# Two transformer layers with attention, squared-ReLU MLPs and gated projections

A Trainium2 kernel in Tile, and a series of changes to it. Each change is traced through the code, then its result is given.

The kernel streams weights as chunks: SyncE loads `raw`, ScalarE copies it to an F32R `hi`, VectorE subtracts to get `lo`, and TensorE multiplies both parts into PSUM. `Program.run` walks the chunks and advances generators that evacuate and post-process finished banks, so the Python order fixes the order in which instructions are handed to Tile. In `mlp`, single outputs share the bank `acc[0]`, while half of the down projection is formed from seven products per pair of `h` tiles, kept in `acc[1]` to `acc[7]` over 32 steps. `finish` combines the seven sums, transposes them on TensorE, adds them into `x` and spawns the next normalisation. Tile supplies the semaphores and gives each tag its slots in the order of first writes.

## The inputs

The reference program's inputs, by name, type and shape:

~~~text
x: float32 [1, 256, 2048]
p: float32 [2, 1, 256, 256]
a_w_in: float32 [1, 2048, 9216]
a_w_out: float32 [1, 1024, 2048]
b_w_qg: float32 [1, 2048, 2096]
b_w_out: float32 [1, 2048, 2048]
kv_norm_g: float32 [2048]
w_kv_shared: float32 [2048, 3072]
cmp_pe_k: float32 [32, 128]
cmp_w1_k: float32 [4096, 256]
cmp_w2_k: float32 [256, 128]
cmp_pe_v: float32 [32, 128]
cmp_w1_v: float32 [4096, 256]
cmp_w2_v: float32 [256, 128]
attn_norm_g: float32 [2, 2048]
mlp_norm_g: float32 [2, 2048]
mlp_w1: float32 [2, 2048, 8192]
mlp_w2: float32 [2, 8192, 2048]
ple_norm_g: float32 [2, 2048]
ple_w_gate: float32 [2, 2048, 2048]
ple_w_proj: float32 [2, 256, 2048]
final_norm_g: float32 [2048]
~~~

## The kernel

This version passes the check below. Parts that the changes do not touch are left out, as marked.

~~~python
import math
from contextlib import ExitStack
import numpy as np
import concourse.bass as bass
import concourse.tile as tile
from concourse import mybir
from concourse._compat import with_exitstack
F32 = mybir.dt.float32
F32R = mybir.dt.float32r
AF = mybir.ActivationFunctionType
ALU = mybir.AluOpType
P = 128
D = 2048
T = 256
KT = D // P
DH = 128
EPS = 1e-6
SCALE = DH ** -0.5
NEG = -1e30
TINY = 1e-20
HA = 8
NGA = 3
HB = 16
GB = 4
NFB = 4
CH = 1024
ROPE_SWAP = [(j + 16) % 32 for j in range(32)]
WARM_UP = 7
DMA_AHEAD = 7
DMA_AHEAD_LATER = 10
R7_BUFS = 2
SPLIT_AHEAD = 3
RAW_BUFS, HI_BUFS, LO_BUFS = 4, 6, 5
G_ATTN, G_MLP, G_PLE, G_KV, G_FIN = 0, 2, 4, 6, 7
def f32(ap):
    return ap.bitcast(F32)
class Program:
    def __init__(self):
        self.steps, self.active, self.waiting, self.after = [], [], [], []
    def op(self, fn):
        self.steps.append((None, fn))
    def chunk(self, src, fn, kind="w"):
        self.steps.append(((src, kind), fn))
    def collect(self, fn):
        kept, self.steps = self.steps, []
        fn()
        got, self.steps = self.steps, kept
        return got
    def advance(self):
        started, self.waiting = self.waiting, []
        going = []
        for g in self.active + started:
            try:
                (self.after if next(g) == "tensor" else going).append(g)
            except StopIteration:
                pass
        self.active = going
    def finish_tensor(self):
        after, self.after = self.after, []
        for g in after:
            self.begin(g)
# ... lines 62 to 68 left out
    def begin(self, g):
        try:
            next(g)
            self.active.append(g)
        except StopIteration:
            pass
    def spawn(self, g):
        next(g)
        self.waiting.append(g)
    def run(self, load, copy, sub):
        units = [u for u, _ in self.steps if u is not None]
        raw, hi, lo = {}, {}, {}
        loaded = at = copied = subbed = 0
        held = {"w": 0, "A": 0}
        for unit, fn in self.steps:
            if unit is None:
                g = fn()
                if g is not None:
                    self.begin(g)
                continue
            starting = at < KT // 2
            if starting:
                self.advance()
            ahead = max(0, min(SPLIT_AHEAD, at - KT // 2 + 2))
            far = at + (DMA_AHEAD if at < 100 else DMA_AHEAD_LATER)
            while loaded < len(units) and loaded <= far:
                src, kind = units[loaded]
                if kind in held:
                    if held[kind] >= {"w": RAW_BUFS, "A": R7_BUFS}[kind]:
                        break
                    held[kind] += 1
                raw[loaded] = load(loaded, src, kind)
                loaded += 1
            def subtract():
                nonlocal subbed
                kind = units[subbed][1]
                lo[subbed] = sub(subbed, raw.pop(subbed), hi[subbed], kind)
                if kind in "wB":
                    held[kind.replace("B", "A")] -= 1
                subbed += 1
            while copied < loaded and copied <= at + ahead + (ahead > 0):
                kind = units[copied][1]
                if kind in "BC":
                    before = max(n for n in range(copied) if units[n][1] == "DB"["BC".index(kind)])
                    while subbed <= before:
                        subtract()
                hi[copied] = copy(copied, raw[copied], kind)
                copied += 1
            while subbed < copied and subbed <= at + ahead:
                subtract()
            if not starting:
                self.advance()
            self.waiting += fn(hi.pop(at), lo.pop(at)) or []
            self.finish_tensor()
            at += 1
        self.until(lambda: not self.active and not self.waiting)
@with_exitstack
def kernel_body(ctx: ExitStack, tc: tile.TileContext, a: dict, out: bass.AP):
# ... lines 127 to 129 left out
    const = ctx.enter_context(tc.tile_pool(name="const", bufs=1))
    xpool = ctx.enter_context(tc.tile_pool(name="x", bufs=1))
    stat = ctx.enter_context(tc.tile_pool(name="stat", bufs=2))
    tmp = ctx.enter_context(tc.tile_pool(name="tmp", bufs=2))
    xap = ctx.enter_context(tc.tile_pool(name="xa", bufs=KT))
    wpool = ctx.enter_context(tc.tile_pool(name="w", bufs=4))
    pspool = ctx.enter_context(tc.tile_pool(name="ps", bufs=1, space=bass.MemoryType.PSUM))
    cur = {}
    def open_pool(key):
        es = ExitStack()
        cur[key] = es.enter_context(tc.tile_pool(name=key, reuse_waits="tile", bufs=1))
        cur[key + "/es"] = es
    def close_pool(key):
        cur.pop(key)
        cur.pop(key + "/es").close()
    def bank():
        return pspool.tile([P, 512], F32, tag="mm", name="mm", bufs=4)
    def banks2():
        return pspool.tile([P, 2, 512], F32, tag="at", name="at", bufs=2)
    gains = const.tile([P, 8, KT], F32, name="gains")
    xp = [xpool.tile([P, 2 * T], F32, name=f"x{j}") for j in range(KT // 2)]
    x = [xp[k // 2][:, k % 2 * T:(k % 2 + 1) * T] for k in range(KT)]
    ones = const.tile([P, P], F32, name="ones")
# ... lines 153 to 155 left out
    ident = const.tile([P, P], F32, name="ident")
    ropeC = const.tile([32, T], F32, name="ropeC")
    ropeS = const.tile([32, T], F32, name="ropeS")
    pair = const.tile([P, 64], F32, name="pair")
    warm = const.tile([P, 1], F32, name="warm")
    nc.scalar.copy(warm, ones[:, :1])
    def load_x(j):
        nc.sync.dma_start(xp[j], a["xT"][:, j * 2 * T:(j + 1) * 2 * T])
    seven = {}
    def load(n, src, kind):
        if kind == "A":
            t = cur["h"].tile([P, 2 * CH], F32, tag="r7", name="r7", bufs=R7_BUFS)
            for i in range(2):
                nc.sync.dma_start(t[:, i * CH:(i + 1) * CH], src[i])
            seven["load"] = t
            return t
        if kind != "w":
            return seven["load"]
        t = wpool.tile([P, CH], F32, tag="raw", name="raw", bufs=RAW_BUFS)
        for c in pieces(n):
            nc.sync.dma_start(t[:, c], src[:, c])
        if n < KT // 2 - 1:
            load_x(n + 1)
        return t
    def pieces(n):
        return [slice(0, CH // 2), slice(CH // 2, CH)] if n == 0 else [slice(0, CH)]
    def part_of(t, kind):
        if kind == "A":
            return t[:, 512:1536]
        if kind == "D":
            return t[:, 1536:]
        return seven["T"]
    def copy(n, t, kind):
        hi = wpool.tile([P, CH], F32R, tag="hi", name="whi", bufs=HI_BUFS)
        if kind != "w":
            src = part_of(t, kind)
            nc.scalar.copy(hi[:, :src.shape[1]], src)
            return hi
        for c in pieces(n):
            nc.scalar.copy(hi[:, c], t[:, c])
        return hi
    def sub(n, t, hi, kind):
        lo = wpool.tile([P, CH], F32R, tag="lo", name="wlo", bufs=LO_BUFS)
        if kind != "w":
            src = part_of(t, kind)
            w = src.shape[1]
            nc.vector.tensor_sub(lo[:, :w], src, f32(hi)[:, :w])
            if kind == "D":
                s = seven["T"] = cur["h"].tile([P, CH], F32, tag="T", name="T", bufs=1)
                b11_22 = t.rearrange("p (a b c) -> p a b c", a=2, b=2)[:, :, 1, :]
                nc.vector.tensor_add(s.rearrange("p (a c) -> p a c", a=2), b11_22,
                                     t[:, None, :512].to_broadcast([P, 2, 512]))
            if kind == "B":
                s = seven["T"]
                nc.vector.tensor_add(s[:, :512], s[:, :512], t[:, 1536:])
                nc.vector.tensor_add(s[:, 512:], s[:, :512], t[:, CH:1536])
            return lo
        for c in pieces(n):
            nc.vector.tensor_sub(lo[:, c], t[:, c], f32(hi)[:, c])
        return lo
    class Norm:
        def __init__(self):
            self.acc, self.n, self.done, self.r = None, 0, 0, None
        def square(self, k, eng=None):
            s = stat.tile([P, T], F32, tag="acc", name="acc") if self.n == 0 else \
                tmp.tile([P, T], F32, tag="sq", name="sq", bufs=3)
# ... lines 222 to 229 left out
        def add(self, s, eng=None):
            if s is not self.acc:
                (eng or nc.vector).tensor_add(self.acc, self.acc, s)
            self.done += 1
        def column(self, parts):
            ps = banks2()[:, 0, :] if parity[0] else bank()
            for j in range(2):
# ... lines 237 to 240 left out
        def root(self, ps):
            self.v, self.z = (stat.tile([P, 2], F32, tag=n, name=n) for n in ("sv", "sz"))
            nc.vector.tensor_scalar(self.v, ps[:, :2], 1.0 / D, EPS, op0=ALU.mult, op1=ALU.add)
            nc.scalar.activation(self.z, self.v, AF.Sqrt)
        def invert(self):
            v, z = self.v, self.z
            y, r = (stat.tile([P, 2], F32, tag=n, name=n) for n in ("sy", "col"))
# ... lines 248 to 251 left out
            self.diag = stat.tile([P, T], F32, tag="diag", name="diag", bufs=1)
# ... lines 253 to 255 left out
        def spread(self, ps):
            nc.tensor.matmul(ps[:, 128:128 + T], ones, self.diag, start=True, stop=True)
            return ps[:, 128:128 + T]
        def factor(self, roped=False):
# ... lines 260 to 270 left out
            r = stat.tile([P, T], F32, tag="sr", name="sr", bufs=1)
            nc.scalar.copy(r, rp)
            if roped:
                yield
                self.rc = stat.tile([P, T], F32, tag="rc", name="rc", bufs=1)
                self.rs = stat.tile([32, T], F32, tag="rs", name="rs", bufs=1)
# ... lines 277 to 281 left out
        def rb(self):
            return self.r
    def split_hi(k, gi):
        t = xap.tile([P, 2 * T], F32R, tag="xa", name="xa")
        nc.scalar.activation(t[:, :T], x[k], AF.Identity, scale=gains[:, gi, k:k + 1])
        return t
    def split_lo(t, k, gi):
        nc.vector.scalar_tensor_tensor(t[:, T:], x[k], gains[:, gi, k:k + 1], f32(t[:, :T]),
                                       op0=ALU.mult, op1=ALU.subtract)
    def split_x(k, gi, to):
        t = split_hi(k, gi)
        yield
        split_lo(t, k, gi)
        to[k] = t
    def renorm(k, gi, to, norm):
        t = split_hi(k, gi)
        s = norm.square(k)
        yield
        split_lo(t, k, gi)
        to[k] = t
        norm.add(s)
    def have(acts, k):
        prog.until(lambda: acts[k] is not None)
        return acts[k]
    def mm_tile(ps, hi, lo, col, rhs, first, last):
        nc.tensor.matmul(ps, hi[:, col:col + P], rhs, start=first, stop=False)
        nc.tensor.matmul(ps[:, :T], lo[:, col:col + P], rhs[:, :T], start=False, stop=last)
    def sum_halves(ps):
        s = tmp.tile([P, T], F32, tag="es", name="es", bufs=4)
        nc.scalar.copy(s, ps[:, :T])
        t = tmp.tile([P, T], F32, tag="et", name="et", bufs=7)
        nc.vector.tensor_add(t, ps[:, T:], s)
        return t
    parity = [0]
    def four_banks():
        parity[0] ^= 1
        if parity[0]:
            return [bank() for _ in range(4)]
        return [p[:, i, :] for p in (banks2(), banks2()) for i in range(2)]
    def delayed(g, n):
        for _ in range(n):
            yield
        yield from g
    def quad(src, nk, acts, done, hooks=None, single_ring=False, late=False):
        st = []
        for c in range(nk // 2):
            def step(hi, lo, c=c):
                if c == 0:
                    st.extend([bank() for _ in range(4)] if single_ring else four_banks())
                for i in range(2):
                    have(acts, 2 * c + i)
                for f in range(4):
                    for i in range(2):
                        k = 2 * c + i
                        mm_tile(st[f], hi, lo, i * 512 + f * P, acts[k], k == 0, k == nk - 1)
                if c < nk // 2 - 1:
                    return []
                return [delayed(done(f, st[f]), f // 2 if late else 0) for f in range(4)]
            prog.chunk(src(c), step)
            for fn in (hooks or {}).get(c, ()):
                prog.op(fn)
    def single(src, acts, done, mid=(), ring=bank, one_half=False):
        st = []
        for c in range(2):
            def step(hi, lo, c=c):
                if c == 0:
                    st.append(ring())
                for i in range(8):
                    k = 8 * c + i
                    if one_half:
                        xg, ps = have(acts, k), st[0][:, :T]
                        wh, wl = hi[:, i * P:(i + 1) * P], lo[:, i * P:(i + 1) * P]
                        nc.tensor.matmul(ps, wh, xg[:, :T], start=k == 0, stop=False)
                        nc.tensor.matmul(ps, wh, xg[:, T:], start=False, stop=False)
                        nc.tensor.matmul(ps, wl, xg[:, :T], start=False, stop=k == KT - 1)
                        continue
                    mm_tile(st[0], hi, lo, i * P, have(acts, k), k == 0, k == KT - 1)
                return [done(st[0])] if c else []
            prog.chunk(src(c), step)
            if c == 0:
                for fn in mid:
                    prog.op(fn)
    def token_major(src, acts, done, hooks=None, ring=bank):
        st = []
        for c in range(KT // 2):
            def step(hi, lo, c=c):
                if c == 0:
                    if ring is bank:
                        st.extend([bank(), bank()])
                    else:
                        b = banks2()
                        st.extend([b[:, 0, :], b[:, 1, :]])
                for i in range(2):
                    k = 2 * c + i
                    xg = have(acts, k)
                    wh, wl = hi[:, i * 512:(i + 1) * 512], lo[:, i * 512:(i + 1) * 512]
                    for j in range(2):
                        xh, xl = xg[:, j * P:(j + 1) * P], xg[:, T + j * P:T + (j + 1) * P]
                        nc.tensor.matmul(st[j], xh, wh, start=k == 0, stop=False)
                        nc.tensor.matmul(st[j], xl, wh, start=False, stop=False)
                        nc.tensor.matmul(st[j], xh, wl, start=False, stop=k == KT - 1)
                return [done(j, st[j]) for j in range(2)] if c == KT // 2 - 1 else []
# ... lines 384 to 386 left out
    def to_head(ps, norm, dst, roped, mark, late=0):
# ... lines 388 to 396 left out
        else:
            sh = tmp.tile([32, T], F32, tag="rsh", name="rsh", bufs=2)
            nc.vector.stream_shuffle(sh, t[:32, :], ROPE_SWAP)
            nc.vector.tensor_mul(dst, t, norm.rc)
            nc.vector.tensor_mul(sh, sh, norm.rs)
            nc.vector.tensor_add(dst[:32, :], dst[:32, :], sh)
        mark()
    def split_to(dst, src):
        nc.scalar.copy(dst[:, :T], src)
        yield
        nc.vector.tensor_sub(dst[:, T:], src, f32(dst[:, :T]))
    def add_to_x(k, ps):
        nc.vector.tensor_add(x[k], ps[:, :T], x[k])
        nc.vector.tensor_add(x[k], ps[:, T:], x[k])
    def new_x():
        return [None] * KT
    def out_proj(src, nk, oT, gi, to, norm, hooks, single_ring):
        for q in range(4):
            def done(f, ps, q=q):
                add_to_x(4 * q + f, ps)
                yield
                yield from renorm(4 * q + f, gi, to, norm)
            quad(lambda c, q=q: src[q * (nk // 2) + c], nk, oT, done, hooks if q == 0 else None,
                 single_ring and q == 0, True)
            if q == 0 and single_ring:
                prog.op(lambda: parity.__setitem__(0, 1))
    def mlp(layer, xg, norm, to, norm2):
        h = [None] * (4 * KT)
        kept, forms, acc = {}, {}, []
        def halves(ps):
            s = cur["h"].tile([P, 2 * T], F32, tag="ew", name="ew", bufs=3)
            nc.scalar.copy(s, ps)
            return s
        def mono():
            if not acc:
                at = [banks2(), banks2()]
                acc.extend([at[0][:, 0, :], at[0][:, 1, :], at[1][:, 0, :], at[1][:, 1, :]])
            return acc[0]
        def up_done(k, ps, alone=True):
            if alone:
                s = halves(ps)
                t = tmp.tile([P, T], F32, tag="et", name="et", bufs=7)
                nc.vector.tensor_add(t, s[:, :T], s[:, T:])
            else:
                t = sum_halves(ps)
            yield
            while norm.r is None:
                yield
            nc.vector.scalar_tensor_tensor(t, t, 0.0, norm.rb, op0=ALU.max, op1=ALU.mult)
            yield
            nc.scalar.activation(t, t, AF.Square)
            ht = cur["h"].tile([P, 2 * T], F32R, tag="h", name="h", bufs=KT)
            yield from split_to(ht, t)
            h[k] = ht
            kept[k] = t
            if k % 2 == 0:
                return
            yield
            one, two = kept.pop(k - 1), kept.pop(k)
            a11, a21, a12, a22 = one[:, :P], one[:, P:], two[:, :P], two[:, P:]
            s = cur["h"].tile([P, 2 * T], F32, tag="ew", name="ew", bufs=3)
            d1, s2, s3, s4 = (s[:, i * P:(i + 1) * P] for i in range(4))
            nc.vector.tensor_sub(d1, a21, a22)
            nc.vector.tensor_sub(s3, a11, a21)
            nc.vector.tensor_sub(s2, d1, a11)
            nc.vector.tensor_add(s4, a12, s2)
            yield
            sh = cur["h"].tile([P, 2 * T], F32R, tag="fh", name="fh", bufs=5)
            nc.scalar.copy(sh, s)
            yield
            sl = cur["h"].tile([P, 2 * T], F32R, tag="fl", name="fl", bufs=5)
            nc.vector.tensor_sub(sl, s, f32(sh))
            forms[k // 2] = sh, sl
        def seven_products(j, which):
            def put(i, act, hi, lo, col):
                ah, al = act
                wh, wl = hi[:, col:col + 512], lo[:, col:col + 512]
                nc.tensor.matmul(acc[1 + i], ah, wh, start=j == 0, stop=False)
                nc.tensor.matmul(acc[1 + i], al, wh, start=False, stop=False)
                nc.tensor.matmul(acc[1 + i], ah, wl, start=False, stop=j == 31)
            def plain(k, half):
                t = have(h, k)
                return t[:, half * P:(half + 1) * P], t[:, T + half * P:T + (half + 1) * P]
            def form(i):
                prog.until(lambda: j in forms)
                return tuple(t[:, i * P:(i + 1) * P] for t in forms[j])
            def step(hi, lo):
                if which == "A":
                    if j == 0:
                        acc.extend(bank() for _ in range(4))
                    put(3, plain(2 * j, 0), hi, lo, 0)
                    put(4, plain(2 * j + 1, 0), hi, lo, 512)
                elif which == "D":
                    put(5, form(3), hi, lo, 0)
                elif which == "B":
                    put(0, form(0), hi, lo, 0)
                    put(1, form(2), hi, lo, 512)
                else:
                    put(2, form(1), hi, lo, 0)
                    put(6, plain(2 * j + 1, 1), hi, lo, 512)
                    forms.pop(j)
                    if j == 31:
                        return [finish()]
                return []
            prog.chunk([a["w2s"][(layer * 32 + j) * 2 + i] for i in range(2)], step, which)
        def finish():
            p5, p7, p6, p1, p2, p3, p4 = acc[1:]
            c = cur["h"].tile([P, 2 * CH], F32, tag="r7", name="r7", bufs=R7_BUFS)
            c11, c21, c12, c22 = (c[:, i * 512:(i + 1) * 512] for i in range(4))
            u = cur["h"].tile([P, CH], F32, tag="T", name="T", bufs=1)
            s = cur["h"].tile([P, 2 * T], F32, tag="ew", name="ew", bufs=3)
            nc.scalar.copy(c11, p1)
            nc.scalar.copy(s, p5)
            nc.vector.tensor_add(u[:, :512], p6, c11)
            nc.vector.tensor_add(u[:, 512:], p7, u[:, :512])
            yield
            nc.vector.tensor_add(c11, p2, c11)
            nc.vector.tensor_add(c21, p4, u[:, 512:])
            yield
            nc.vector.tensor_sub(c22, s, u[:, 512:])
            nc.vector.tensor_add(c12, p3, s)
            nc.vector.tensor_sub(c12, c12, u[:, :512])
            yield "tensor"
            flat = []
            for n in range(2):
                flat.append(banks2().rearrange("p a b -> p (a b)"))
                for i in range(4):
                    for m in range(2):
                        src = c[:, (2 * n + m) * 512 + i * P:(2 * n + m) * 512 + (i + 1) * P]
                        nc.tensor.transpose(flat[n][:, (2 * i + m) * P:(2 * i + m + 1) * P], src, ident)
            yield
            for n in range(2):
                for i in range(2):
                    y = xp[4 + 2 * n + i]
                    nc.vector.tensor_add(y, flat[n][:, i * 512:(i + 1) * 512], y)
                    for k in (8 + 4 * n + 2 * i, 9 + 4 * n + 2 * i):
                        prog.spawn(renorm(k, G_PLE + layer, to, norm2))
                    if n + i < 2:
                        yield
        def down_done(b, k, ps):
            s = halves(ps)
            nc.vector.tensor_add(x[k], s[:, :T], x[k])
            nc.vector.tensor_add(x[k], s[:, T:], x[k])
            if b == NFB - 1:
                yield
                yield from renorm(k, G_PLE + layer, to, norm2)
        parts = [(j, n) for j in range(32) for n in ("AD", "B", "C")]
        alone = [0]
        def then_parts():
            n = alone[0]
            alone[0] += 1
            for _ in range(2 if n in (11, 84, 86, 88, 90) else 1):
                if parts:
                    j, which = parts.pop(0)
                    for p in which:
                        seven_products(j, p)
        quad(lambda c: a["w1"][layer * 128 + c], KT, xg, lambda f, ps: up_done(f, ps, False),
             {4: [norm.factor]}, late=True)
        for b in range(NFB):
            for f in range(0 if b else 4, KT):
                base = layer * 128 + 8 + 2 * (b * KT + f - 4)
                single(lambda c, base=base: a["w1"][base + c], xg, lambda ps, k=b * KT + f: up_done(k, ps), ring=mono)
                then_parts()
            for f in range(8):
                base = layer * 64 + 2 * (b * 8 + f)
                hb = Shifted(h, b * KT)
                single(lambda c, base=base: a["w2d"][base + c], hb, lambda ps, b=b, f=f: down_done(b, f, ps), ring=mono)
                then_parts()
        assert not parts
        prog.op(lambda: parity.__setitem__(0, 0))
    class Shifted:
        def __init__(self, items, by):
            self.items, self.by = items, by
        def __getitem__(self, k):
            return self.items[self.by + k]
    def load_p(layer, to):
        for k in range(2):
            s = cur["h"].tile([P, T], F32, tag="ps", name="ps", bufs=2)
            nc.gpsimd.dma_start(s, a["pT"][layer][:, k * T:(k + 1) * T])
            t = cur["h"].tile([P, 2 * T], F32R, tag="pg", name="pg", bufs=2)
            yield
            yield from split_to(t, s)
            to[k] = t
    def ple(layer, pg, xg, norm, nxt, norm2, last):
        pj = [None] * KT
        pair_of = {}
        def last_gate(ps):
            k = KT - 1
            prog.until(lambda: norm2.done == k)
            t = tmp.tile([P, T], F32, tag="et", name="et", bufs=7)
            nc.vector.tensor_mul(t, ps[:, :T], norm.rb)
            nc.scalar.activation(t, t, AF.Sigmoid)
            nc.scalar.activation(warm, ones[:, :1], AF.Sqrt)
            nc.vector.tensor_mul(t, t, pj[k])
            nc.vector.tensor_add(x[k], x[k], t)
            s = norm2.square(k, nc.vector)
            col = norm2.column([norm2.acc, s])
            norm2.root(col)
            nc.scalar.activation(x[k], x[k], AF.Identity, scale=gains[:, G_FIN, k:k + 1])
            norm2.invert()
            r = norm2.spread(col)
            for i, (k0, n) in enumerate([(0, 1), (1, 1)] + [(2 * j, 2) for j in range(1, KT // 2)]):
                y = xp[k0 // 2][:, k0 % 2 * T:(k0 % 2 + n) * T]
                y3 = y.rearrange("p (n t) -> p n t", t=T)
# ... lines 601 to 604 left out
        def gate_done(k, ps):
            t = sum_halves(ps)
            for _ in range(k % 4 // 2):
                yield
            while norm.r is None:
                yield
            nc.vector.tensor_mul(t, t, norm.rb)
            yield
            nc.scalar.activation(t, t, AF.Sigmoid)
# ... lines 614 to 616 left out
            yield
            if last or k < 12:
                s = norm2.square(k)
                if last:
                    nc.scalar.activation(x[k], x[k], AF.Identity, scale=gains[:, G_FIN, k:k + 1])
                yield
                norm2.add(s)
            else:
                yield from renorm(k, G_KV, nxt, norm2)
        for q in range(4):
            def proj_done(f, ps, q=q):
                s = tmp.tile([P, T], F32, tag="es", name="es", bufs=4)
                nc.scalar.copy(s, ps[:, :T])
                if f % 2 == 0:
                    pair_of[q, f // 2] = f32(cur["h"].tile([P, 2 * T], F32R, tag="h", name="h", bufs=KT))
                t = pair_of[q, f // 2][:, f % 2 * T:(f % 2 + 1) * T]
                nc.vector.tensor_add(t, ps[:, T:], s)
                pj[4 * q + f] = t
                return
                yield
            quad(lambda c, q=q: a["w_proj"][layer * 4 + q], 2, pg, proj_done)
            if q == 0:
                prog.op(lambda: parity.__setitem__(0, 0))
            hooks = {4: [norm.factor]} if q == 0 else {}
            if q == 3 and not last:
                for c in range(6):
                    hooks[c] = [lambda k=k: split_x(k, G_KV, nxt) for k in (2 * c, 2 * c + 1)]
            if q == 3 and last:
                for f in range(4):
                    single(lambda c, f=f: a["w_gl"][2 * f + c], xg,
                           (lambda ps, k=12 + f: gate_done(k, ps)) if f < 3 else last_gate,
                           ring=lambda: banks2()[:, 0, :], one_half=f == 3)
            else:
                quad(lambda c, q=q: a["w_gate"][layer * 32 + q * 8 + c], KT, xg,
                     lambda f, ps, q=q: gate_done(4 * q + f, ps), hooks)
    n_a0, n_m0, n_p0, n_b1, n_m1, n_p1, n_fin = (Norm() for _ in range(7))
    x_a0, x_m0, x_p0, x_kv, x_a1, x_m1, x_p1 = (new_x() for _ in range(7))
    def start0():
        ps = bank()
# ... lines 656 to 659 left out
        cur["mA0"] = pa.tile([P, NGA * P], F32, name="mA0")
        cur["mA1"] = pa.tile([P, NGA * T], F32, name="mA1")
    def tables():
        nc.sync.dma_start(ident, a["ident"])
        nc.sync.dma_start(ropeC, a["ropeC"])
        nc.sync.dma_start(ropeS, a["ropeS"])
        nc.sync.dma_start(cur["mA0"], a["mA0"])
        nc.sync.dma_start(cur["mA1"], a["mA1"])
    prog.op(start0)
    def start_x(k):
        return split_x(k, G_ATTN, x_a0)
    prog.op(lambda: start_x(0))
    prog.op(lambda: start_x(1))
    def square_pair(j):
        pa = cur["A"]
        if j == 0:
            cur["sum2"] = pa.tile([P, NGA * (P + T)], F32, name="p", tag="p")[:, :2 * T]
        total = cur["sum2"]
        s = pa.tile([P, 2 * T], F32, tag="v1", name="v1", bufs=3) if j else total
# ... lines 679 to 682 left out
        if j == KT // 2 - 1:
            n_a0.acc = stat.tile([P, T], F32, tag="acc", name="acc")
# ... lines 685 to 688 left out
    def qk_done(h, i, ps):
        if i == 0:
            qk[h] = cur["A"].tile([P, 6 * T], F32, tag="qk", name="qk", bufs=2)
            ready[h] = 0
        def mark():
            ready[h] += 1
        yield from to_head(ps, n_a0, qk[h][:, i * T:(i + 1) * T], True, mark)
    def v_done(u, j, ps):
        while n_a0.r is None:
            yield
        v = cur["A"].tile([P, 512], F32, tag="v1", name="v1", bufs=3) if j else \
            cur["A"].tile([P, 2, 512], F32R, tag="v0", name="v0", bufs=3)
# ... lines 701 to 707 left out
    def a_scores(h):
# ... lines 709 to 717 left out
        p = pa.tile([P, NGA * (P + T)], F32, tag="p", name="p")
        s4 = pa.tile([P, 4], F32, tag="s4", name="s4", bufs=2)
# ... lines 720 to 734 left out
    def a_transpose(h):
# ... lines 736 to 746 left out
        pt = cur["A"].tile([P, NGA, 2, T], F32R, tag="pt", name="pt", bufs=2)
        pl = cur["A"].tile([P, w], F32, tag="pl", name="pl", bufs=2)
# ... lines 749 to 754 left out
    def a_pv(h, wide=False):
# ... lines 756 to 770 left out
        o = cur["A"].tile([P, 2 * T], F32R, tag="oT", name="oT", bufs=HA)
        yield from split_to(o, pv)
        oT[h] = o
    def v_unit(u, hooks=None, ring=bank):
        token_major(lambda c: a["w_v"][u * 8 + c], x_a0, lambda j, ps: v_done(u, j, ps), hooks, ring)
    hooks = {c: [lambda k=k: start_x(k) for k in (2 * c + 2, 2 * c + 3)] for c in range(7)}
# ... lines 777 to 779 left out
    for h in range(HA):
        for i in range(6):
            single(lambda c, h=h, i=i: a["w_qk"][(h * 6 + i) * 2 + c], x_a0,
                   lambda ps, h=h, i=i: qk_done(h, i, ps),
                   [lambda h=h: a_scores(h - 1)] if h and i == 1 else
                   [lambda h=h: a_transpose(h - 1)] if h and i == 3 else
                   [lambda i=i: square_pair(2 * i)] if not h and i < 4 else ())
            if not h and i < 4:
                prog.op(lambda i=i: square_pair(2 * i + 1))
            if not h and i == 3:
                prog.op(lambda: n_a0.factor(True))
            if 0 < h < HA - 1 and i == 4:
                prog.op(lambda h=h: a_pv(h - 1))
        u = (1, 2, None, 3, 4, None, None, 5)[h]
# ... lines 794 to 796 left out
        elif u:
            v_unit(u)
    out_proj(a["w_oA"], HA, oT, G_MLP, x_m0, n_m0,
             {0: [lambda: a_pv(HA - 2, True)], 1: [lambda: a_pv(HA - 1, True)]}, True)
    prog.op(lambda: close_pool("A"))
    prog.op(lambda: open_pool("h"))
    p0, p1 = [None] * 2, [None] * 2
    prog.op(lambda: load_p(0, p0))
    mlp(0, x_m0, n_m0, x_p0, n_p0)
    ple(0, p0, x_p0, n_p0, x_kv, n_b1, False)
    kvt, zt = {}, {}
    def start1():
        while x_kv[KT - 1] is None or n_b1.r is None:
            yield
        close_pool("h")
        open_pool("O")
        for g in range(GB):
            kvt["k", g] = k_or_o()
        open_pool("B")
        pb = cur["B"]
        value_tiles("vs", pb)
        kvt["vc"] = pb.tile([P, 2, GB * DH], F32R, name="vc")
        nc.gpsimd.memset(f32(kvt["vc"]), 0.0)
        kvt["m0"] = pb.tile([P, P], F32, name="m0")
        kvt["m1"] = pb.tile([P, T], F32, name="m1")
        kvt["mc"] = pb.tile([P, 2, 2, 16], F32, name="mc")
        nc.gpsimd.dma_start(kvt["m0"], a["mB0"])
        nc.gpsimd.dma_start(kvt["m1"], a["mB1"])
        nc.gpsimd.dma_start(kvt["mc"], a["mC"])
        kvt["gs"] = pb.tile([P, 2, 64], F32, name="gs")
        for j in range(2):
            kvt["pc", j] = pb.tile([P, 2, P], F32, name=f"pc{j}")
            nc.gpsimd.memset(kvt["pc", j], 0.0)
        for n in ("w2_k", "w2_v"):
            zt[n] = pb.tile([P, 2, DH], F32, name=n)
            nc.gpsimd.dma_start(zt[n], a[n])
        for n in ("rcC", "rcS"):
            zt[n] = pb.tile([64, 32], F32, name=n)
            nc.gpsimd.dma_start(zt[n], a[n])
        open_pool("C")
        pc = cur["C"]
        for n in ("rk", "rv"):
            zt[n] = pc.tile([P, GB * T], F32, name=n)
        for j in range(2):
            zt["z", j] = pc.tile([P, 8, 2, GB, 16], F32R, name=f"z{j}")
            nc.gpsimd.memset(f32(zt["z", j]), 0.0)
        for n in ("pe_k", "pe_v"):
            zt[n] = pc.tile([P, 32], F32, name=n)
            nc.gpsimd.dma_start(zt[n], a[n])
    KW = 16 + 2 * T
    def k_or_o():
        return cur["O"].tile([P, 2 * KW], F32R, tag="ko", name="ko", bufs=HB // 2)
    def kt(g, part):
        return kvt["k", g][:, part * KW:(part + 1) * KW]
    def kt_blocks(g, part, i):
        return kt(g, part)[:, 16:].rearrange("p (j n t) -> p j n t", j=2, n=2)[:, :, i, :]
    def raw_quad(n, i, hooks=None):
        def done(f, ps):
            def mark():
                ready[n] = ready.get(n, 0) + 1
            yield from to_head(ps, n_b1, lambda: zt[n][:, f * T:(f + 1) * T], False, mark, f)
        quad(lambda c: a["w_kv"][i * 8 + c], KT, x_kv, done, hooks)
    def key_quad(n, i, which, hooks=None):
        def done(f, ps):
            t = tmp.tile([P, T], F32, tag="et", name="et", bufs=7)
# ... lines 862 to 869 left out
    def value_unit(n, i, hooks=None):
        def done(j, ps):
            col = n_b1.col[:, j:j + 1]
            if (n, 0) not in kvt:
# ... lines 874 to 883 left out
    def z_group(n, b):
        prog.until(lambda: ready.get("r" + n) == GB)
        raw, pe, z = zt["r" + n], zt["pe_" + n], zt["z", b % 2]
        zf = cur["C"].tile([P, GB, 15, 8], F32, tag="zf", name="zf", bufs=2)
# ... lines 888 to 899 left out
        ready["z", n, b] = True
    def compress(n, ring, then):
        st = []
        for c in range(8):
            def step(hi, lo, c=c):
                b = c // 2
                prog.until(lambda: ("z", n, b) in ready)
                z = zt["z", b % 2]
                if c == 0:
                    st.append(ring()[:, :256])
                for i in range(4):
                    zl = z[:, 4 * (c % 2) + i].rearrange("p a g n -> p (a g n)")
                    cols = slice(i * 256, (i + 1) * 256)
                    nc.tensor.matmul(st[0], zl, hi[:, cols], start=c == 0 and i == 0, stop=False)
                    nc.tensor.matmul(st[0], zl, lo[:, cols], start=False, stop=c == 7 and i == 3)
                return [gelu(n, st[0])] if c == 7 else []
# ... lines 916 to 920 left out
    def gelu(n, ps):
        s = tmp.tile([P, T], F32, tag="et", name="et", bufs=7)
# ... lines 923 to 928 left out
        t = tmp.tile([64, T], F32, tag="et", name="et", bufs=7)
        u = tmp.tile([64, T], F32, tag="et", name="et", bufs=7)
# ... lines 931 to 944 left out
        uT = cur["B"].tile([P, P], F32, name="uT", tag="uT", bufs=2)
# ... lines 946 to 949 left out
    def comp_k(uT):
# ... lines 951 to 955 left out
        kc = cur["B"].tile([64, DH], F32, name="kc")
        nc.scalar.mul(kc, ps[:64, :DH], 0.5)
        yield
        w = cur["B"].tile([64, 32], F32, name="kcr")
# ... lines 960 to 986 left out
    def zipped(one, two):
        for i in range(max(len(one), len(two))):
            prog.steps += one[i] if i < len(one) else []
            prog.steps += two[i] if i < len(two) else []
# ... lines 991 to 997 left out
    def both(f, g):
        zipped(by_chunk(prog.collect(f)), by_chunk(prog.collect(g)))
# ... lines 1000 to 1007 left out
    def value_tiles(n, pool):
        kvt[n, 0] = pool.tile([P, 2, GB * DH], F32R, name=n + "0")
        kvt[n, 1] = pool.tile([P, GB * DH], F32, name=n + "1")
    def start_heads():
        close_pool("C")
        open_pool("S")
    prog.op(start_heads)
    def pt_tile():
        return cur["S"].tile([P, 6 * T], F32R, tag="pt", name="pt", bufs=1)
    def q_tile():
        return cur["S"].tile([P, 2 * T], F32R, tag="qT", name="qT", bufs=1)
# ... lines 1019 to 1049 left out
    def q_done(h, ps):
        t = tmp.tile([P, T], F32, tag="et", name="et", bufs=7)
        sh = tmp.tile([32, T], F32, tag="rsh", name="rsh", bufs=2)
# ... lines 1053 to 1061 left out
    def b_scores(h, ring=bank):
# ... lines 1063 to 1078 left out
        p = ps.tile([P, 3 * T], F32, tag="p", name="p", bufs=2)
        nm = ps.tile([P, 6], F32, tag="nm", name="nm", bufs=3)
        sums = ps.tile([P, 3, 2], F32, tag="sums", name="sums", bufs=3)
        ce = ps.tile([P, 32], F32, tag="ce", name="ce", bufs=3)
# ... lines 1083 to 1114 left out
    def b_transpose(h):
# ... lines 1116 to 1124 left out
        pl = cur["S"].tile([P, T], F32, tag="pl", name="pl", bufs=1)
# ... lines 1126 to 1132 left out
    pairs = {}
    def b_pv(h, wide=False):
        prog.until(lambda: ("bT", h) in sm and "vc" in ready)
        g = h // 4
# ... lines 1137 to 1139 left out
        for b, v in enumerate((kvt["vs", 0], kvt["vw", 0], kvt["vc"])):
# ... lines 1141 to 1143 left out
            if b < 2:
                nc.tensor.matmul(pv[:, P:], kvt[("vs", "vw")[b], 1][:, c], pl[:, b * P:(b + 1) * P],
                                 start=False, stop=False)
        yield
        if h % 2 == 0:
            pairs[h] = k_or_o()
        o = pairs[h - h % 2][:, h % 2 * 2 * T:(h % 2 + 1) * 2 * T]
        yield from split_to(o, pv)
        oB[h] = o
    for h in range(HB):
        mid = [lambda h=h: b_pv(h - 4)] if h >= 4 else []
        if h >= 3:
            mid.append(lambda h=h: b_transpose(h - 3))
        single(lambda c, h=h: a["w_q"][2 * h + c], x_a1, lambda ps, h=h: q_done(h, ps), mid, one_half=True)
        if h:
            prog.op(lambda h=h: b_scores(h - 1))
    hooks = {0: [lambda: b_pv(HB - 4, True), lambda: b_transpose(HB - 3)],
             1: [lambda: b_scores(HB - 1, banks2)],
             2: [lambda: b_pv(HB - 3, True), lambda: b_transpose(HB - 2)],
             4: [lambda: b_pv(HB - 2, True), lambda: b_transpose(HB - 1)],
             5: [lambda: b_pv(HB - 1, True)]}
    out_proj(a["w_oB"], HB, oB, G_MLP + 1, x_m1, n_m1, hooks, True)
    for key in ("S", "B", "O"):
        prog.op(lambda key=key: close_pool(key))
    prog.op(lambda: open_pool("h"))
    prog.op(lambda: load_p(1, p1))
    mlp(1, x_m1, n_m1, x_p1, n_p1)
    ple(1, p1, x_p1, n_p1, None, n_fin, True)
    prog.run(load, copy, sub)
    close_pool("h")
def _quads(w):
    k, n = w.shape
    return w.reshape(k // 256, 2, P, n // 512, 512).transpose(3, 0, 2, 1, 4).reshape(-1, P, CH)
def _singles(w):
    n = w.shape[1] // P
    return w.reshape(2, 8, P, n, P).transpose(3, 0, 2, 1, 4).reshape(-1, P, CH)
def _sevens(w):
    w = w.reshape(-1, 2, P, 2, 512)
    one = np.concatenate([w[:, 0, :, 1], w[:, 0, :, 0]], 2)
    two = np.concatenate([w[:, 1, :, 0], w[:, 1, :, 1]], 2)
    return np.stack([one, two], 1).reshape(-1, P, CH)
def _feature_major(v):
    k = v.shape[1]
    return v.T.reshape(k // P, P, -1).transpose(1, 0, 2).reshape(P, -1)
def _tables():
# ... lines 1189 to 1191 left out
    def cs(pos):
        ang = pos.astype(f)[:, None] * inv[None, :]
        c, s = np.cos(ang).astype(f), np.sin(ang).astype(f)
        return np.concatenate([c, c], 1), np.concatenate([-s, s], 1)
# ... lines 1196 to 1198 left out
    c, s = cs(np.tile(cmp_pos, GB))
# ... lines 1200 to 1243 left out
def kernel(**inputs):
# ... lines 1245 to 1251 left out
    args = {n: nc.dram_tensor(f"in_{n}", v.shape, _mybir.dt.from_np(v.dtype), kind="ExternalInput").ap()
            for n, v in laid.items()}
    out = nc.dram_tensor("out_0", (P, KT * T), F32, kind="ExternalOutput").ap()
# ... lines 1255 to 1260 left out
~~~

## The check

Each version is built for the chip and then run in the instruction-level simulator with its race detector on. The run must end, and the outputs must be finite and agree with the reference within bounds. A version can fail by a data race (a PSUM bank conflict among them), a semaphore race, a deadlock, NaN or inf, wrong values, a read of memory that it has not written, or a refusal by the build. The simulator fills memory that was never written with NaN and refuses most reads of bytes that still belong to an earlier tile. Tile gives a tile its slot at its first write; tiles of one tag take their slots in the order in which the code first writes them, while other ready work may be reordered; a deadlock over slots is found when the kernel is built.

## Change 1, to the kernel above

~~~diff
--- before.py
+++ after.py
@@ -99,23 +99,15 @@
                     held[kind] += 1
                 raw[loaded] = load(loaded, src, kind)
                 loaded += 1
-            def subtract():
-                nonlocal subbed
+            while copied < loaded and copied <= at + ahead + (ahead > 0):
+                hi[copied] = copy(copied, raw[copied], units[copied][1])
+                copied += 1
+            while subbed < copied and subbed <= at + ahead:
                 kind = units[subbed][1]
                 lo[subbed] = sub(subbed, raw.pop(subbed), hi[subbed], kind)
                 if kind in "wB":
                     held[kind.replace("B", "A")] -= 1
                 subbed += 1
-            while copied < loaded and copied <= at + ahead + (ahead > 0):
-                kind = units[copied][1]
-                if kind in "BC":
-                    before = max(n for n in range(copied) if units[n][1] == "DB"["BC".index(kind)])
-                    while subbed <= before:
-                        subtract()
-                hi[copied] = copy(copied, raw[copied], kind)
-                copied += 1
-            while subbed < copied and subbed <= at + ahead:
-                subtract()
             if not starting:
                 self.advance()
             self.waiting += fn(hi.pop(at), lo.pop(at)) or []
~~~

The change removes the inner `subtract` function and the loop that ran pending subtractions before copying a "B" or "C" chunk, leaving plain copy and subtract loops. Two things are to be checked: whether `seven["T"]` exists and holds the sum a chunk needs when `copy` reads it, and whether each `lo` from `sub` still completes its `hi` to the intended weights within the bounds.

`ahead` is 3 once `at` reaches 9, so in iteration `at` the copy loop reaches unit `at + 4` and the subtract loop after it reaches `at + 3`. When unit i is copied, units up to i - 2 have been subtracted. Two "w" chunks of a single stand between each "D" and its "B", so "D" is unit i - 3 and `seven["T"]` exists. "B" and "C" are three apart too, until `then_parts` pops both at 84, 86, 88 and 90. There, for j = 28 to 31, `copy` for "C" reads the sum before "B" has updated it.

One iteration later, `sub` for that "C" runs after the in-place `tensor_add`s of "B", which Tile keeps behind the copy's read. It forms `lo` as the new sum minus the old `hi`, so `hi` plus `lo` is still the new sum to within the F32R rounding of `lo`. `put` omits only `al` times `wl`, here as everywhere. With a large `lo` that costs an F32R rounding in 4 of 32 steps; no weight is lost, which the bounds allow.

Verdict: it passes the check.

Result: the version passed the check.

## Change 2, to the kernel above

This one passes the check and is taken as given; a later change starts from it.

~~~diff
--- before.py
+++ after.py
@@ -340,12 +340,20 @@
             prog.chunk(src(c), step)
             for fn in (hooks or {}).get(c, ()):
                 prog.op(fn)
-    def single(src, acts, done, mid=(), ring=bank, one_half=False):
+    def single(src, acts, done, mid=(), ring=bank, one_half=False, twos=False):
         st = []
         for c in range(2):
             def step(hi, lo, c=c):
                 if c == 0:
                     st.append(ring())
+                if twos and c == 0:
+                    for i in range(0, 8, 2):
+                        for j in (i, i + 1):
+                            nc.tensor.matmul(st[0], hi[:, j * P:(j + 1) * P], have(acts, j), start=j == 0, stop=False)
+                        for j in (i, i + 1):
+                            nc.tensor.matmul(st[0][:, :T], lo[:, j * P:(j + 1) * P], have(acts, j)[:, :T],
+                                             start=False, stop=False)
+                    return []
                 for i in range(8):
                     k = 8 * c + i
                     if one_half:
~~~

## Change 3, to the kernel above

~~~diff
--- before.py
+++ after.py
@@ -427,11 +427,13 @@
             s = cur["h"].tile([P, 2 * T], F32, tag="ew", name="ew", bufs=3)
             nc.scalar.copy(s, ps)
             return s
+        opened = [0]
         def mono():
+            opened[0] += 1
             if not acc:
                 at = [banks2(), banks2()]
                 acc.extend([at[0][:, 0, :], at[0][:, 1, :], at[1][:, 0, :], at[1][:, 1, :]])
-            return acc[0]
+            return acc[2 if opened[0] == 2 else 0]
         def up_done(k, ps, alone=True):
             if alone:
                 s = halves(ps)
~~~

The change counts the calls of `mono` and returns `acc[2]` instead of `acc[0]` on the second call in each `mlp`. Two things are to be checked: whether `up_done` has copied the second unit out of `acc[2]` before `put` opens its own sum there, and whether the two `banks2` tiles behind `acc` still get their `at` slots without a circular wait.

The second call of `mono` belongs to the single for k = 5, and the chunk behind that single is "B" of j = 0. The single's second `step` returns `up_done`; `run` calls `self.advance()` before the next `fn`, so `halves` issues `nc.scalar.copy(s, ps)` over all 512 columns, and the sum is then taken from `s`. Only afterwards does "B" issue `put(1, ...)` into `acc[2]`. Tile orders that write behind the copy, and `start` at j == 0 discards the old bits.

`out_proj` leaves `parity` so that the `mlp` quad takes "mm" banks and sets it to 1; `column` therefore takes one of the two `at` slots, and `at[0]` keeps the other. The first write of `at[1]` now comes in this single. The "A" chunk before it called `have(h, 0)`, which ends only when `up_done` has passed `while norm.r is None`, so `spread` and `nc.scalar.copy(r, rp)` are already issued. The column tile's release needs nothing behind the single on TensorE, and `at[1]` takes its slot.

Verdict: it passes the check.

Result: the version passed the check.

## Change 4, on top of change 2

~~~diff
--- before.py
+++ after.py
@@ -29,6 +29,7 @@
 DMA_AHEAD = 7
 DMA_AHEAD_LATER = 10
 R7_BUFS = 2
+H_BUFS = 20
 SPLIT_AHEAD = 3
 RAW_BUFS, HI_BUFS, LO_BUFS = 4, 6, 5
 G_ATTN, G_MLP, G_PLE, G_KV, G_FIN = 0, 2, 4, 6, 7
@@ -428,7 +429,7 @@
                  single_ring and q == 0, True)
             if q == 0 and single_ring:
                 prog.op(lambda: parity.__setitem__(0, 1))
-    def mlp(layer, xg, norm, to, norm2):
+    def mlp(layer, xg, norm, to, norm2, pg):
         h = [None] * (4 * KT)
         kept, forms, acc = {}, {}, []
         def halves(ps):
@@ -453,7 +454,7 @@
             nc.vector.scalar_tensor_tensor(t, t, 0.0, norm.rb, op0=ALU.max, op1=ALU.mult)
             yield
             nc.scalar.activation(t, t, AF.Square)
-            ht = cur["h"].tile([P, 2 * T], F32R, tag="h", name="h", bufs=KT)
+            ht = cur["h"].tile([P, 2 * T], F32R, tag="h", name="h", bufs=H_BUFS)
             yield from split_to(ht, t)
             h[k] = ht
             kept[k] = t
@@ -508,7 +509,7 @@
                 return []
             prog.chunk([a["w2s"][(layer * 32 + j) * 2 + i] for i in range(2)], step, which)
         def finish():
-            p5, p7, p6, p1, p2, p3, p4 = acc[1:]
+            p3, p5, p7, p6, p1, p2, p4 = acc[1:]
             c = cur["h"].tile([P, 2 * CH], F32, tag="r7", name="r7", bufs=R7_BUFS)
             c11, c21, c12, c22 = (c[:, i * 512:(i + 1) * 512] for i in range(4))
             u = cur["h"].tile([P, CH], F32, tag="T", name="T", bufs=1)
@@ -548,29 +549,40 @@
             if b == NFB - 1:
                 yield
                 yield from renorm(k, G_PLE + layer, to, norm2)
-        parts = [(j, n) for j in range(32) for n in ("AD", "B", "C")]
-        alone = [0]
-        def then_parts():
-            n = alone[0]
-            alone[0] += 1
-            for _ in range(2 if n in (11, 84, 86, 88, 90) else 1):
-                if parts:
-                    j, which = parts.pop(0)
-                    for p in which:
-                        seven_products(j, p)
+        def up(k):
+            base = layer * 128 + 8 + 2 * (k - 4)
+            single(lambda c: a["w1"][base + c], xg, lambda ps: up_done(k, ps), ring=mono, twos=True)
+        def down(b, f):
+            base = layer * 64 + 2 * (b * 8 + f)
+            single(lambda c: a["w2d"][base + c], Shifted(h, b * KT), lambda ps: down_done(b, f, ps),
+                   ring=mono, twos=True)
         quad(lambda c: a["w1"][layer * 128 + c], KT, xg, lambda f, ps: up_done(f, ps, False),
              {4: [norm.factor]}, late=True)
+        order = [("u", k) for k in range(4, KT)]
         for b in range(NFB):
-            for f in range(0 if b else 4, KT):
-                base = layer * 128 + 8 + 2 * (b * KT + f - 4)
-                single(lambda c, base=base: a["w1"][base + c], xg, lambda ps, k=b * KT + f: up_done(k, ps), ring=mono)
-                then_parts()
-            for f in range(8):
-                base = layer * 64 + 2 * (b * 8 + f)
-                hb = Shifted(h, b * KT)
-                single(lambda c, base=base: a["w2d"][base + c], hb, lambda ps, b=b, f=f: down_done(b, f, ps), ring=mono)
-                then_parts()
-        assert not parts
+            nxt = [("u", k) for k in range((b + 1) * KT, (b + 2) * KT)] if b < NFB - 1 else []
+            d = [("d", b, f) for f in range(8)]
+            order += d[:4] + nxt[:4] + d[4:] + nxt[4:]
+        parts = [(j, n) for j in range(32) for n in ("AD", "B", "C")]
+        made = {k: -2 for k in range(4)}
+        done = 0
+        for n, what in enumerate(order):
+            if what[0] == "u":
+                up(what[1])
+                made[what[1]] = n
+            else:
+                down(*what[1:])
+            last = len(order) - 2
+            if n == len(order) - 7:
+                prog.op(lambda: load_p(layer, pg))
+            while done < len(parts) and n <= last and done < len(parts) * n / last:
+                j, which = parts[done]
+                if made.get(2 * j + 1, n) > n - 2:
+                    break
+                for p in which:
+                    seven_products(j, p)
+                done += 1
+        assert done == len(parts)
         prog.op(lambda: parity.__setitem__(0, 0))
     class Shifted:
         def __init__(self, items, by):
@@ -578,12 +590,13 @@
         def __getitem__(self, k):
             return self.items[self.by + k]
     def load_p(layer, to):
+        s = cur["h"].tile([P, 2 * T], F32, tag="ew", name="ew", bufs=3)
+        nc.gpsimd.dma_start(s, a["pT"][layer])
+        yield
+        yield
         for k in range(2):
-            s = cur["h"].tile([P, T], F32, tag="ps", name="ps", bufs=2)
-            nc.gpsimd.dma_start(s, a["pT"][layer][:, k * T:(k + 1) * T])
-            t = cur["h"].tile([P, 2 * T], F32R, tag="pg", name="pg", bufs=2)
-            yield
-            yield from split_to(t, s)
+            t = cur["h"].tile([P, 2 * T], F32R, tag="h", name="h", bufs=H_BUFS)
+            yield from split_to(t, s[:, k * T:(k + 1) * T])
             to[k] = t
     def ple(layer, pg, xg, norm, nxt, norm2, last):
         pj = [None] * KT
@@ -636,7 +649,7 @@
                 s = tmp.tile([P, T], F32, tag="es", name="es", bufs=4)
                 nc.scalar.copy(s, ps[:, :T])
                 if f % 2 == 0:
-                    pair_of[q, f // 2] = f32(cur["h"].tile([P, 2 * T], F32R, tag="h", name="h", bufs=KT))
+                    pair_of[q, f // 2] = f32(cur["h"].tile([P, 2 * T], F32R, tag="h", name="h", bufs=H_BUFS))
                 t = pair_of[q, f // 2][:, f % 2 * T:(f % 2 + 1) * T]
                 nc.vector.tensor_add(t, ps[:, T:], s)
                 pj[4 * q + f] = t
@@ -809,8 +822,7 @@
     prog.op(lambda: close_pool("A"))
     prog.op(lambda: open_pool("h"))
     p0, p1 = [None] * 2, [None] * 2
-    prog.op(lambda: load_p(0, p0))
-    mlp(0, x_m0, n_m0, x_p0, n_p0)
+    mlp(0, x_m0, n_m0, x_p0, n_p0, p0)
     ple(0, p0, x_p0, n_p0, x_kv, n_b1, False)
     kvt, zt = {}, {}
     def start1():
@@ -1174,8 +1186,7 @@
     for key in ("S", "B", "O"):
         prog.op(lambda key=key: close_pool(key))
     prog.op(lambda: open_pool("h"))
-    prog.op(lambda: load_p(1, p1))
-    mlp(1, x_m1, n_m1, x_p1, n_p1)
+    mlp(1, x_m1, n_m1, x_p1, n_p1, p1)
     ple(1, p1, x_p1, n_p1, None, n_fin, True)
     prog.run(load, copy, sub)
     close_pool("h")
~~~

The change reorders and paces the `mlp` work, uses `twos` there, raises the `h` ring to `H_BUFS`, moves `load_p` late into the `ew` and `h` rings, and reorders the unpacking in `finish`. Two things are to be checked: whether the names in `finish` match the banks that `put` fills, and whether each new `h` tile's slot is released by readers that do not wait on it.

`put` writes product i to `acc[1 + i]`: "B" fills `acc[1]` and `acc[2]`, "C" `acc[3]` and `acc[7]`, "A" `acc[4]` and `acc[5]`, "D" `acc[6]`. `finish` now unpacks `p3, p5, p7, p6, p1, p2, p4 = acc[1:]`, so `p1` is `acc[5]` and `p2` is `acc[6]`, products 4 and 5. By `_sevens`, a11 times its weights is product 3 and a12 times its weights is product 4, and `c11` has to be their sum. It becomes product 4 plus the `form(3)` product, while product 3 is read as `p6`. Six of the seven names denote another product's bank.

With `H_BUFS = 20`, h[20] takes the slot of h[0]. All eight downs of block 0 precede its single, and at n = 24 the pacing has admitted 26 parts, of which j = 0 needs three. The two tiles of `load_p`, queued at n = 85, follow h[44] and h[45], whose readers are block 2's downs and parts 66 and 68, all queued earlier. The slots turn over, `finish` runs, and x[8] to x[15] receive wrong sums.

Verdict: it gives wrong values.

Result: the version gave wrong values.

~~~text
output 0 (1, 256, 2048): relative error 1.094e+00 (under 2e-2 is asked for); farthest at (0, 238, 1668): -41.64811325073242 for 16.65045928955078
~~~

## Change 5, on top of change 1

~~~diff
--- before.py
+++ after.py
@@ -523,8 +523,8 @@
                     nc.vector.tensor_add(y, flat[n][:, i * 512:(i + 1) * 512], y)
                     for k in (8 + 4 * n + 2 * i, 9 + 4 * n + 2 * i):
                         prog.spawn(renorm(k, G_PLE + layer, to, norm2))
-                    if n + i < 2:
-                        yield
+                if n == 0:
+                    yield
         def down_done(b, k, ps):
             s = halves(ps)
             nc.vector.tensor_add(x[k], s[:, :T], x[k])
~~~

The change replaces the three yields in the last loop of `finish` with one between `n == 0` and `n == 1`, so four `renorm` generators are spawned per step. Two things are to be checked: whether the `sq` slots that `square` takes in one step can be released without a circular wait, and whether each spawned `renorm` reads `x[k]` after its `tensor_add` from `flat`.

Tag `sq` has 3 slots, and a slot returns only after `norm.add` has read it. One single follows the last "C", so when the first gate chunk calls `advance`, `active` holds its `down_done` and then `finish`, and four `proj_done` are starting. `down_done` enters `renorm(7)` and takes one `sq`. `finish` at n == 0 then spawns 8, 9, 10 and 11, and `spawn` runs each through its square: five `sq` tiles before any add.

Square 10, to which `renorm` passes no `eng` as `last_gate` does, is ScalarE work and waits for the slot of 7, 8 or 9. The earliest release, `norm.add` for 7, is issued in the next `advance` on VectorE, behind the `tensor_add`s of `proj_done`. Those need `nc.scalar.copy(s, ps[:, :T])`, which stands behind square 10 on ScalarE. Both queues are strict FIFO, as the Trainium skill's PSUM page states, so in the order in which the code issues this work the circle closes.

Each `tensor_add` into `xp[4 + 2 * n + i]` precedes the spawns for its two `k`, so the reads of `x[k]` are ordered. The build finds the deadlock over `sq`.

Verdict: it deadlocks.

Result: the version deadlocked.

~~~text
DeadlockException: Deadlock detected!
Tile raw_11513 (needed by I-11514, InstDMACopy from kernel.py::168) is waiting for a slot of tag 'raw' (without tag= or offset=, a tile's tag is its name) of pool 'w' (bufs=4); all of that tag's slots are held by raw_11326, raw_11350, raw_11401, raw_11463.
Tile mm_11443 (needed by I-11447, InstMatmult from kernel.py::299) is waiting for a slot of tag 'mm' (without tag= or offset=, a tile's tag is its name) of pool 'ps' (bufs=4); all of that tag's slots are held by mm_11363, mm_11364, mm_11365, mm_11366.
Tile sq_11423 (needed by I-11424, InstActivation from kernel.py::217) is waiting for a slot of tag 'sq' (without tag= or offset=, a tile's tag is its name) of pool 'tmp' (bufs=3); all of that tag's slots are held by sq_11409, sq_11414, sq_11418.
[cut]
~~~
